# A change to a kernel

A Trainium2 kernel in Tile for eight cores. Each change is traced through the code before it is run; then its result is given, and at the end why.

## The inputs

From the reference program:

~~~python
D_MODEL = 2048
BATCH = 1
SEQ = 512
DEPTH = 1
N_META = 16
CHUNK = 64
N_HEADS_A = 8
HEAD_DIM_K = 128
HEAD_DIM_V = 128
QK_DIM = N_HEADS_A * HEAD_DIM_K
V_DIM = N_HEADS_A * HEAD_DIM_V
CONV_K = 4
POOL_WINDOWS = (2, 4, 8, 16)
N_POOL_GROUPS = 4
POOL_GROUP_DIM = 256
POOL_DIM = N_POOL_GROUPS * POOL_GROUP_DIM
FFN_DIM = -(-(8 * D_MODEL) // (3 * 256)) * 256
RMS_EPS = 1e-6
L2_EPS = 1e-6
IN_SIZES = (QK_DIM, QK_DIM, V_DIM, V_DIM, N_HEADS_A, N_HEADS_A, POOL_DIM, D_MODEL, D_MODEL)
IN_DIM = QK_DIM * 2 + V_DIM * 2 + N_HEADS_A * 2 + POOL_DIM + D_MODEL * 2
kernel_name = 'hybrid_gated_deltanet_multiscale_pool_block'
_drawn_inputs = setup_float32
def setup_float32(seed: int = 0) -> dict:
    key = jax.random.key(0)
    ks = jax.random.split(key, 20)
    f32 = jnp.float32
    nrm = lambda k, shape, scale: jax.random.normal(k, shape, f32) * scale
    gain = lambda k, shape: 1.0 + 0.02 * jax.random.normal(k, shape, f32)
    dt_init = jnp.exp(jax.random.uniform(ks[5], (DEPTH, N_HEADS_A), f32, np.log(1e-3), np.log(1e-1)))
    return {
        'x': nrm(ks[0], (BATCH, SEQ, D_MODEL), 1.0),
        'meta_tokens': nrm(ks[1], (N_META, D_MODEL), 1.0),
        'norm_mix_w': gain(ks[2], (DEPTH, D_MODEL)),
        'w_in': nrm(ks[3], (DEPTH, D_MODEL, IN_DIM), D_MODEL ** -0.5),
        'conv_w': nrm(ks[4], (DEPTH, CONV_K, 2 * QK_DIM + V_DIM), CONV_K ** -0.5),
        'a_log': jnp.log(jax.random.uniform(ks[6], (DEPTH, N_HEADS_A), f32, 1.0, 16.0)),
        'dt_bias': dt_init + jnp.log(-jnp.expm1(-dt_init)),
        'o_norm_w': gain(ks[7], (DEPTH, HEAD_DIM_V)),
        'w_proj_a': nrm(ks[8], (DEPTH, V_DIM, D_MODEL), V_DIM ** -0.5),
        'pool_w': nrm(ks[9], (DEPTH, N_POOL_GROUPS, POOL_GROUP_DIM, POOL_GROUP_DIM), POOL_GROUP_DIM ** -0.5),
        'pool_scale': gain(ks[10], (DEPTH, POOL_DIM)),
        'w_proj_b': nrm(ks[11], (DEPTH, POOL_DIM, D_MODEL), POOL_DIM ** -0.5),
        'w_out': nrm(ks[12], (DEPTH, D_MODEL, D_MODEL), D_MODEL ** -0.5),
        'norm_ffn_w': gain(ks[13], (DEPTH, D_MODEL)),
        'w_ffn_gate': nrm(ks[14], (DEPTH, D_MODEL, FFN_DIM), D_MODEL ** -0.5),
        'w_ffn_up': nrm(ks[15], (DEPTH, D_MODEL, FFN_DIM), D_MODEL ** -0.5),
        'w_ffn_down': nrm(ks[16], (DEPTH, FFN_DIM, D_MODEL), FFN_DIM ** -0.5),
        'norm_final_w': gain(ks[17], (D_MODEL,)),
    }
def setup_float32(seed=0):
    import zlib
    import numpy as np
    out = dict(_drawn_inputs(seed))
    spreads = {}
    factors = {'norm_mix_w': 3.821,
     'o_norm_w': 27.66,
     'pool_scale': 22.708,
     'norm_ffn_w': 14.935,
     'norm_final_w': 7.997}
    for name, (base, spread) in spreads.items():
        noise = np.random.default_rng([zlib.crc32(name.encode()), seed]).standard_normal(out[name].shape)
        drawn = base * np.exp(spread * noise) if base else spread * noise
        out[name] = __import__('jax').numpy.asarray(drawn.astype(out[name].dtype))
    for name, factor in factors.items():
        out[name] = (out[name] * factor).astype(out[name].dtype)
    return out
def setup_inputs():
    return {k: jnp.asarray(v).astype(jnp.bfloat16) for k, v in setup_float32(0).items()}
~~~

## The kernel

This version passes the check below. Parts that the changes do not touch are left out, as marked.

~~~python
import numpy as np
import ml_dtypes
import concourse.bass as bass
from concourse import mybir
BF = mybir.dt.bfloat16
F32 = mybir.dt.float32
OP = mybir.AluOpType
AF = mybir.ActivationFunctionType
ET = mybir.EngineType
GROUPS = [list(range(8))]
C3 = ("core_a", "core_b", "hbm")
def input_shard_spec():
    return {
        "x": (None, C3, None),
        "a_log": (None, C3),
        "dt_bias": (None, C3),
        "w_proj_a": (None, None, C3),
        "w_proj_b": (None, None, C3),
        "w_out": (None, None, C3),
        "pool_w": (None, ("core_a", "core_b"), None, "hbm"),
        "pool_scale": (None, C3),
        "norm_ffn_w": (None, C3),
        "norm_final_w": (C3,),
        "w_ffn_gate": (None, None, C3),
        "w_ffn_up": (None, None, C3),
        "w_ffn_down": (None, None, C3),
    }
def _consts():
    bf = ml_dtypes.bfloat16
    i = np.arange(128)[:, None]
    j = np.arange(128)[None, :]
    ident = (i == j).astype(np.float32)
    masks = []
    for l in range(7):
        b = 1 << l
        masks.append(((i // (2 * b) == j // (2 * b)) & ((i // b) % 2 == 1) & ((j // b) % 2 == 0)).astype(np.float32))
    up = (i <= j).astype(np.float32)
    mt = np.where(i <= j, 0.0, -1e30).astype(np.float32)
    ms = np.where(j < i, 0.0, 1e30).astype(np.float32)
    cb = np.stack([ident, np.ones((128, 128), np.float32)] + masks + [mt, ms], axis=1).astype(bf)
    cf = np.stack([up, mt, ms, ident, np.ones((128, 128), np.float32)], axis=1).astype(np.float32)
    pw = np.zeros((4, 128, 3, 128), np.float32)
    s = np.arange(128)[:, None]
    t = np.arange(128)[None, :]
    for g in range(4):
        win = 2 << g
        pw[g, :, 0] = ((s <= t) & (t - s < win)) / win - (s == t)
        pw[g, :, 1] = ((t + 128 - s) < win) / win
        sm = np.arange(16)[:, None]
        pw[g, :16, 2] = ((t + 16 - sm) < win) / win
    return cb, cf, pw.astype(bf)
def _spec():
    t = {}
    def a(name, shape, dt, b, d):
        t[name] = (shape, dt, b, d)
    a("cb", [11, 128], BF, 0, 9)
    a("cf", [5, 128], F32, 0, 8)
    a("epst", [4], F32, 0, 9)
    a("xm", [2048], BF, 0, 3)
    a("sq", [2048], BF, 0, 1)
    a("ss", [4], F32, 0, 1)
    a("wn", [16], BF, 0, 1)
    a("warm", [512], BF, 0, 1)
    a("wnr", [128], BF, 0, 0)
    a("of32", [128], F32, 0, 1)
    a("diagf", [64], F32, 0, 1)
    a("rsb", [64], F32, 0, 1)
    a("rbx", [8, 64], F32, 0, 5)
    a("rt", [4], F32, 0, 3)
    a("rtj", [128], F32, 0, 3)
    a("zr", [512], BF, 4, 4)
    a("diag", [16], BF, 0, 1)
    a("hm", [16, 16], BF, 0, 4)
    for j in range(4):
        a(f"hx{j}", [4, 64], BF, 0, 1)
        a(f"hn{j}", [8, 4, 64], BF, 0, 5)
        a(f"hc{j}", [4, 8, 64], BF, 1, 2)
    a("xg", [8, 256], BF, 0, 4)
    a("w_k", [16, 128], BF, 0, 2)
    a("w_q", [16, 128], BF, 0, 2)
    a("w_v", [16, 128], BF, 0, 4)
    a("w_vp", [16, 144], BF, 0, 2)
    a("cw", [3, 4], BF, 0, 4)
    a("dg", [12, 128], BF, 1, 4)
    a("w_z", [16, 128], BF, 1, 4)
    a("w_g0", [16, 256], BF, 0, 1)
    a("w_g1", [16, 256], BF, 2, 5)
# ... lines 88 to 108 left out
    a("vm", [128], BF, 2, 5)
    a("pS", [4, 128], BF, 1, 3)
    a("pm", [128], BF, 1, 3)
    a("ab", [5, 2], F32, 0, 3)
    a("sk", [528], BF, 2, 3)
    a("sqq", [512], BF, 2, 5)
    for n in ("af",):
        a(n, [2], F32, 1, 3)
    a("nega", [1], F32, 1, 3)
    for n in ("t1", "t2", "gg", "beta", "gc", "gl", "eg", "ekd", "egl", "beg", "nke", "r2", "br2", "rr"):
        a(n, [5], F32, 1, 5)
    a("gB", [5, 128], F32, 1, 2)
    a("dT", [4, 128], F32, 2, 2)
    a("dS", [4, 128], F32, 2, 2)
    a("gbs", [4, 128], F32, 2, 2)
# ... lines 124 to 161 left out
    for h in range(2):
# ... lines 163 to 177 left out
        a(f"sst{h}", [2], F32, 7, 8)
        a(f"st{h}", [8, 2], F32, 6, 8)
        a(f"rs{h}", [2], F32, 8, 8)
        a(f"dgr{h}", [2, 128], F32, 8, 8)
        a(f"rbc{h}", [256], F32, 8, 8)
        a(f"tail{h}", [8, 256], BF, 6, 9)
        a(f"tt{h}", [4, 256], BF, 8, 9)
        for i in range(5):
            a(f"act{h}{i}", [8, 256], BF, 6, 9)
    for i in range(3):
        a(f"gs{i}", [256], F32, 8, 8)
        a(f"sg{i}", [256], BF, 8, 8)
        a(f"us{i}", [256], BF, 8, 8)
        a(f"ac{i}", [256], BF, 8, 8)
    for n in range(4):
        a(f"fs{n}", [258], BF, 9, 9)
# ... lines 194 to 199 left out
def _pack(spec):
    size = {n: -(-int(np.prod(s)) * (4 if dt == F32 else 2) // 32) * 32 for n, (s, dt, b, d) in spec.items()}
    off = {}
    for n in sorted(spec, key=lambda n: (-size[n], spec[n][2])):
# ... lines 204 to 210 left out
        off[n] = p
    return off, size, max(off[n] + size[n] for n in off)
def kernel(tc, ins, outs):
    nc = tc.nc
    out = outs[0]
    cb_np, cf_np, pw_np = _consts()
    cb_d = nc.inline_tensor(cb_np, name="cbconst")
    cf_d = nc.inline_tensor(cf_np, name="cfconst")
    pw_d = nc.inline_tensor(pw_np, name="pwconst")
    V, S, P, G, SY = nc.vector, nc.scalar, nc.tensor, nc.gpsimd, nc.sync
    SYNC = mybir.DependencyInfo(mybir.DependencyClass.Sync, mybir.DependencyReason.DATA)
# ... lines 222 to 228 left out
    ):
        tiles = {}
        def T(name, parts=128):
            if name not in tiles:
                shape, dt, b, d = spec[name]
                tiles[name] = pool.tile([parts] + shape, dt, offset=offs_[name], name="t_" + name)
            return tiles[name]
        def ps(shape, tag, dt=F32):
            nb = {"a": 3, "b": 2, "c": 2, "d": 1}[tag]
            return psum.tile(shape, dt, tag=tag, bufs=nb, name="ps" + tag)
        def mm(o, l, r, st, sp):
            return P.matmul(o, lhsT=l, rhs=r, start=st, stop=sp)
        def after(inst, dep):
            tc.add_manual_dep(inst.ins, dep.ins.name, SYNC, reason="queue order")
            return inst
        xm = T("xm", 80)
        cb, cf, wn = T("cb"), T("cf"), T("wn")
        ident, ones = cb[:, 0, :], cb[:, 1, :]
        sq, ss, hm, xg = T("sq", 80), T("ss", 80), T("hm"), T("xg", 64)
        diag, diagf, rsb, rbx, of32 = T("diag", 80), T("diagf", 64), T("rsb"), T("rbx"), T("of32", 64)
        hx = [T(f"hx{j}") for j in range(4)]
        hn = [T(f"hn{j}") for j in range(4)]
        SY.dma_start(out=xm[0:64], in_=ins["x"][0])
        cc1 = tc.collective(replica_groups=GROUPS, shared_outs=[t[:] for t in hn] + [xg[:], rbx[:]], sems=6, stream="hn")
        cc = cc1.__enter__()
        wnr = T("wnr", 16)
        S.dma_start(out=cb[:, 0:2], in_=cb_d[:, 0:2, :])
        S.dma_start(out=wnr[:], in_=ins["norm_mix_w"][0].rearrange("(k p) -> k p", p=128))
        S.preload_act_table_set("natural_log_exp_and_others")
        warm = T("warm")
        V.memset(warm[:], 0.0)
        def warmup(n):
            pwm = ps([128, 512], "b")
            for _ in range(n):
                mm(pwm[:], warm[:, 0:128], warm[:], True, True)
        pid = SY.partition_id()
        vpid = V.partition_id()
        win = ins["w_in"][0].rearrange("(k p) n -> p k n", p=128)
        def wload(dst, col, n, ks=slice(0, 16)):
            return SY.dma_start(out=dst, in_=win[:, ks, bass.ds(pid * n + col, n)])
        w_g = [T("w_g0"), T("w_g1")]
        wload(w_g[0][:, 0:8], 5136 + 2048, 256, slice(0, 8))
        SY.dma_start(out=xm[64:80], in_=ins["meta_tokens"][:, :])
        epst = T("epst")
        for i, v in enumerate([1e-6, 1.28e-10, 1.0]):
            G.memset(epst[:, i:i + 1], v)
        G.memset(of32[:], 1.0)
        e6, eq, e1 = epst[:, 0:1], epst[:, 1:2], epst[:, 2:3]
        gpid = G.partition_id()
        pre = {}
        for nm in "kqv":
            pre[nm] = T("pre" + nm)
            G.memset(pre[nm][:, 0:3], 0.0)
        ab = T("ab")
        G.memset(ab[:], 0.0)
        warmup(6)
        pwn = ps([128, 16], "d", BF)
        P.transpose(pwn[:], wnr[:], cb[0:16, 0, 0:16])
        V.tensor_copy(wn[:], pwn[:])
        S.activation(sq[0:64], xm[0:64], AF.Square, accum_out=ss[0:64, 0:1])
        S.activation(ss[0:64, 1:2], ss[0:64, 0:1], AF.Ln, scale=1.0 / 2048, bias=e6[0:64])
        S.activation(ss[0:64, 1:2], ss[0:64, 1:2], AF.Exp, scale=-0.5)
        hx_i = []
        for j in range(4):
            pt = ps([128, 4, 64], "a", BF)
            for k in range(4):
                P.transpose(pt[:, k], xm[0:64, (4 * j + k) * 128:(4 * j + k + 1) * 128], cb[0:64, 0, 0:64])
            wv = wn[:, 4 * j:4 * j + 4].unsqueeze(2)
            hx_i.append(V.tensor_tensor(hx[j][:], pt[:], wv.to_broadcast([128, 4, 64]), op=OP.mult))
            cc.remote_dma_broadcast_einops(
                hn[j][:].rearrange("p r k t -> p r (k t)"), hx[j][:].rearrange("p k t -> p (k t)"),
                remote_sem=cc.sems[j], repeat="R p f -> S p R f")
        warmup(3)
        V.tensor_scalar(diagf[:], cb[0:64, 0, 0:64], ss[0:64, 1:2], None, op0=OP.mult)
        prs = ps([128, 64], "c")
        mm(prs[:], of32[:], diagf[:], True, True)
        V.tensor_copy(rsb[:], prs[:])
        cc.remote_dma_broadcast_einops(rbx[:], rsb[:], remote_sem=cc.sems[5], repeat="R p f -> S p R f")
        warmup(2)
        cc.remote_dma_broadcast_einops(xg[:], xm[0:64, :], remote_sem=cc.sems[4], rearrange="R p (S c) -> S p R c")
        cc.wait_inc(cc.sems[4], 16, acquire=[xg[:]])
        for j in range(4):
            cc.wait_inc(cc.sems[j], 16, acquire=[hn[j][:]])
        cc.wait_inc(cc.sems[5], 16, acquire=[rbx[:]])
        rb = rbx[:].rearrange("p r t -> p (r t)")
        cc1.__exit__(None, None, None)
        S.activation(sq[64:80], xm[64:80], AF.Square, accum_out=ss[64:80, 0:1])
        S.activation(ss[64:80, 1:2], ss[64:80, 0:1], AF.Ln, scale=1.0 / 2048, bias=e6[64:80])
        S.activation(ss[64:80, 1:2], ss[64:80, 1:2], AF.Exp, scale=-0.5)
        V.tensor_scalar(diag[64:80], cb[64:80, 0, 64:80], ss[64:80, 1:2], None, op0=OP.mult)
        def hnk(kt):
            return hn[kt // 4][:, :, kt % 4, :]
        w_k, w_q, w_v, w_vp, w_z = T("w_k"), T("w_q"), T("w_v"), T("w_vp"), T("w_z")
        adt, pwc, cw = T("adt"), T("pwc"), T("cw")
        after(wload(w_g[0][:, 8:16], 5136 + 2048, 256, slice(8, 16)), hx_i[1])
        for s in range(3):
            i = SY.dma_start(
                out=cw[:, s], in_=ins["conv_w"][0][:, bass.ds(pid * 128 + s * 1024, 128)].rearrange("j c -> c j"))
            if s == 0:
                after(i, hx_i[3])
        SY.dma_start(out=w_vp[:, :, 128:144], in_=win[:, :, 4096:4112])
        wload(w_vp[:, :, 0:128], 4112, 128)
        SY.dma_start(out=cf[:, 0:1], in_=cf_d[:, 0:1, :])
        SY.dma_start(out=adt[:, 0:1], in_=ins["a_log"][0:1, :].partition_broadcast(128).rearrange("p a b -> p (a b)"))
        SY.dma_start(out=adt[:, 1:2], in_=ins["dt_bias"][0:1, :].partition_broadcast(128).rearrange("p a b -> p (a b)"))
        wload(w_k[:], 1024, 128)
        SY.dma_start(out=cb[:, 2:11], in_=cb_d[:, 2:11, :])
        SY.dma_start(out=pwc[:], in_=pw_d[bass.ds(pid // 2, 1)].rearrange("o p a b -> (o p) a b"))
        wload(w_q[:], 0, 128)
        wload(w_v[:], 2048, 128)
        hc = [T(f"hc{j}") for j in range(4)]
        tg = T("tg")
        dg = T("dg")
        def mkdg(s):
            for j in range(4):
                V.tensor_scalar(dg[:, s * 4 + j], ident, cw[:, s, j:j + 1], None, op0=OP.mult)
        pga = [ps([128, 512], "a"), ps([128, 512], "a")]
        for j in range(4):
            for i in range(2):
                for kt in range(4 * j, 4 * j + 4):
                    mm(pga[i][:], w_g[0][:, kt, 128 * i:128 * i + 128], hnk(kt), kt == 0, kt == 15)
            V.tensor_copy(hc[j][:], hn[j][:].rearrange("p r k t -> p k r t"))
            if j == 2:
                for s in (1, 0, 2):
                    mkdg(s)
        for i in range(2):
            V.tensor_tensor(tg[:, i], pga[i][:], rb, op=OP.mult)
        pmt = ps([128, 16, 16], "d")
        for kt in range(16):
            mm(pmt[:, kt], xm[64:80, kt * 128:kt * 128 + 128], diag[64:80], True, True)
        V.tensor_tensor(hm[:], pmt[:], wn[:].unsqueeze(2).to_broadcast([128, 16, 16]), op=OP.mult)
        rt, rtj = T("rt"), T("rtj")
        pS, pm = T("pS"), T("pm", 16)
        pps = [ps([128, 2, 144], "b"), ps([128, 2, 144], "b")]
        for c in range(4):
            for kt in range(16):
                stt = hc[kt // 4][:, kt % 4, 2 * c:2 * c + 2].rearrange("p r t -> p (r t)")
                mm(pps[c // 2][:, c % 2], stt, w_vp[:, kt], kt == 0, kt == 15)
            if c == 1:
                for i in range(4):
                    V.scalar_tensor_tensor(rtj[:], rb[:, 128 * i:128 * i + 128], 1.0, ident, op0=OP.mult, op1=OP.mult,
                                           accum_out=rt[:, i:i + 1])
            if c % 2:
                for i in (c - 1, c):
                    V.tensor_scalar(ab[:, i], pps[c // 2][:, i % 2, bass.ds(vpid + 128, 2, step=8)], rt[:, i:i + 1], None, op0=OP.mult)
        ppm = ps([16, 144], "d")
        for kt in range(16):
            mm(ppm[:], hm[:, kt], w_vp[:, kt], kt == 0, kt == 15)
        V.tensor_copy(ab[0:16, 4], ppm[:, bass.ds(vpid + 128, 2, step=8)])
        V.tensor_copy(pm[:], ppm[:, 0:128])
        af, nega = T("af"), T("nega")
        V.tensor_copy(af[:], adt[:])
        S.activation(nega[:], af[:, 0:1], AF.Exp)
        t1, t2, gg, beta = T("t1"), T("t2"), T("gg"), T("beta")
        V.tensor_scalar(t1[:], ab[:, :, 1], af[:, 1:2], None, op0=OP.add)
        S.activation(t2[:], t1[:], AF.Abs)
        S.activation(t2[:], t2[:], AF.Exp, scale=-1.0)
        S.activation(t2[:], t2[:], AF.Ln, bias=1.0)
        V.scalar_tensor_tensor(t1[:], t1[:], 0.0, t2[:], op0=OP.max, op1=OP.add)
        V.tensor_scalar(gg[:], t1[:], nega[:], -1.0, op0=OP.mult, op1=OP.mult)
        S.activation(beta[:], ab[:, :, 0], AF.Exp, scale=-1.0)
        for i in range(4):
            S.activation(pS[:, i], pps[i // 2][:, i % 2, 0:128], AF.Copy, scale=rt[:, i:i + 1])
        gB = T("gB")
        V.tensor_copy(gB[:], gg[:].unsqueeze(2).to_broadcast([128, 5, 128]))
        V.tensor_scalar(beta[:], beta[:], 1.0, None, op0=OP.add)
        V.reciprocal(beta[:], beta[:])
        pmeta = ps([128, 5, 16], "d")
        def part(p, w, j):
            for kt in range(4 * j, 4 * j + 4):
                r = mm(p[:], w[:, kt], hnk(kt), kt == 0, kt == 15)
            return r
        def meta(i, w):
            for kt in range(16):
                mm(pmeta[:, i], w[:, kt], hm[:, kt], kt == 0, kt == 15)
        pk = ps([128, 512], "a")
        for j in range(3):
            part(pk, w_k, j)
        pgc = ps([128, 512], "c")
        mm(pgc[:, 0:5], cf[:, 0], gg[:], True, True)
        mm(pgc[:, 128:144], gB[0:16, 4], cf[0:16, 0, 0:16], True, True)
        pgb = ps([128, 4, 128], "c")
        for c in range(4):
            mm(pgb[:, c], gB[:, c], cf[:, 0], True, True)
        gc, gl = T("gc"), T("gl")
        V.tensor_copy(gc[:], pgc[:, 0:5])
        V.tensor_copy(gl[:, 0:4], pgb[:, :, 127])
        V.tensor_copy(gl[:, 4:5], pgc[:, 143:144])
        gbs = T("gbs")
        S.copy(gbs[:], pgb[:])
        dT, dS, dSm = T("dT"), T("dS"), T("dSm", 16)
        V.scalar_tensor_tensor(dSm[:], pgc[0:16, 128:144], gc[0:16, 4:5], cb[0:16, 10, 0:16], op0=OP.subtract, op1=OP.add)
        for c in range(4):
            V.scalar_tensor_tensor(dS[:, c], pgb[:, c], gc[:, c:c + 1], cb[:, 10], op0=OP.subtract, op1=OP.add)
        G.tensor_tensor(dT[:], gbs[:], gc[:, 0:4].unsqueeze(2).to_broadcast([128, 4, 128]), op=OP.subtract)
        G.tensor_tensor(dT[:], dT[:], cb[:, 9:10].to_broadcast([128, 4, 128]), op=OP.add)
# ... lines 425 to 452 left out
        cc = cc2.__enter__()
        cc.remote_dma_broadcast_einops(pall[:], pooled[:], remote_sem=cc.sems[0], repeat="R p f -> S p R f")
        cc.wait_inc(cc.sems[0], 16, acquire=[pall[:]])
        after(wload(w_z[:], 3072, 128), k_last)
        pq = ps([128, 512], "a")
# ... lines 458 to 476 left out
        after(wload(w_g[1][:], 5136, 256), q_last)
        after(SY.dma_start(out=poolw[:], in_=ins["pool_w"][0, 0].rearrange("(k p) n -> p k n", p=128)), q_last)
        SY.dma_start(out=pscale[:], in_=ins["pool_scale"][0].rearrange("(p o) -> p o", o=1))
        SY.dma_start(out=onw[:], in_=ins["o_norm_w"][0].rearrange("(p o) -> p o", o=1))
        SY.dma_start(out=nfw[:], in_=ins["norm_ffn_w"][0].rearrange("(k p) -> p k", p=128))
        SY.dma_start(out=wfin[:], in_=ins["norm_final_w"][:].partition_broadcast(128))
        w_a, w_b, w_o = T("w_a"), T("w_b"), T("w_o")
        SY.dma_start(out=w_b[:], in_=ins["w_proj_b"][0].rearrange("(k p) n -> p k n", p=128))
        SY.dma_start(out=w_a[:], in_=ins["w_proj_a"][0].rearrange("(k p) n -> p k n", p=128))
        SY.dma_start(out=w_o[:], in_=ins["w_out"][0].rearrange("(k p) n -> p k n", p=128))
        SY.dma_start(out=cf[:, 3:5], in_=cf_d[:, 3:5, :])
        A, Am = T("A"), T("Am", 16)
        kx = [kT[:, 16 + 128 * c:144 + 128 * c] for c in range(4)]
        pgr = ps([128, 4, 128], "b")
        for c in range(4):
            mm(pgr[:, c], kx[c], kx[c], True, True)
        pgrm = ps([128, 512], "c")
        mm(pgrm[0:16, 0:16], kT[:, 0:16], kT[:, 0:16], True, True)
        for c in range(4):
            mm(pgrm[:, 16 + c:17 + c], sk[:, 16 + 128 * c:144 + 128 * c], ones[:, 0:1], True, True)
        mm(pgrm[0:16, 20:21], sk[:, 0:16], ones[:, 0:1], True, True)
        nke, r2, br2, rr = T("nke"), T("r2"), T("br2"), T("rr")
# ... lines 499 to 510 left out
        def offmask(l, eng):
            t = T(f"off{l % 4}")
            eng.tensor_tensor(t[:], A[:], cb[:, 2 + l:3 + l, :].to_broadcast([128, 4, 128]), op=OP.mult)
            return t
        def offmask_m(l):
            t = T(f"offm{l}", 16)
            G.tensor_tensor(t[:], Am[:].unsqueeze(1), cb[0:16, 2 + l:3 + l, 0:16], op=OP.mult)
            return t
# ... lines 519 to 533 left out
        raw = []
        def fill(n):
            for _ in range(n):
                if queue:
                    queue.pop(0)()
        def add(f, *a):
            queue.append(lambda: f(*a))
        hold = {}
        def evac_q():
            V.tensor_tensor(pre["q"][:, 19:531], pq[:], rb, op=OP.mult)
            V.tensor_copy(pre["q"][:, 3:19], pmeta[:, 1])
        def conv_q(j):
            if j == 0:
                hold["cq"] = ps([128, 512], "a")
            mm(hold["cq"][:], dg[:, j], pre["q"][:, 16 + j:528 + j], j == 0, j == 3)
            if j == 3:
                S.activation(qT[:], hold["cq"][:], AF.Silu)
                S.activation(sqq[:], qT[:], AF.Square, scale=0.128)
                V.tensor_tensor(qd[:], qT[:], egb[:], op=OP.mult)
        def unit_v(kt):
            if kt == 0:
                hold["v"] = ps([128, 512], "a")
            mm(hold["v"][:], w_v[:, kt], hnk(kt), kt == 0, kt == 15)
            if kt == 15:
                meta(2, w_v)
                V.tensor_tensor(pre["v"][:, 19:531], hold["v"][:], rb, op=OP.mult)
                V.tensor_copy(pre["v"][:, 3:19], pmeta[:, 2])
        def conv_v(c):
            if c == 0:
                hold["cv"] = ps([128, 4, 128], "a")
            for j in range(4):
                mm(hold["cv"][:, c], pre["v"][:, 16 + 128 * c + j:144 + 128 * c + j], dg[:, 8 + j], j == 0, j == 3)
            if c == 3:
                S.activation(vt[:], hold["cv"][:], AF.Silu)
                V.tensor_tensor(vb[:], vt[:], rr[:, 0:4].unsqueeze(2).to_broadcast([128, 4, 128]), op=OP.mult)
        def unit_vm():
            pvm = ps([128, 512], "a")
            for j in range(4):
                mm(pvm[0:16, 0:128], pre["v"][:, j:16 + j], dg[:, 8 + j], j == 0, j == 3)
            S.activation(vm[:], pvm[0:16, 0:128], AF.Silu)
            V.tensor_scalar(vbm[:], vm[:], rr[0:16, 4:5], None, op0=OP.mult)
        def unit_zb():
            V.tensor_copy(psf[:], pscale[:])
            V.tensor_copy(nff[:], nfw[:])
            pzb = ps([128, 512], "a")
            for k in range(2):
                mm(pzb[:], poolw[:, k], pair[:, k], k == 0, k == 1)
            V.tensor_scalar(zb[:], pzb[:], psf[:], None, op0=OP.mult)
            cc.remote_dma_broadcast_einops(zball[:], zb[:], remote_sem=cc.sems[1], repeat="R p f -> S p R f")
            cc.wait_inc(cc.sems[1], 16, acquire=[zball[:]])
        def unit_z(kt):
            if kt == 0:
                hold["z"] = ps([128, 512], "a")
            mm(hold["z"][:], w_z[:, kt], hnk(kt), kt == 0, kt == 15)
            if kt == 15:
                assert table[0] == "silu"
                V.tensor_tensor(zr[:], hold["z"][:], rb, op=OP.mult)
                S.activation(zs[:], zr[:], AF.Silu)
                V.tensor_scalar(zw[:], zs[:], onw[:], None, op0=OP.mult)
        def unit_g(i, kt):
            if kt == 0:
                hold["g"] = ps([128, 512], "a")
            mm(hold["g"][:], w_g[1][:, kt, 128 * i:128 * i + 128], hnk(kt), kt == 0, kt == 15)
            if kt == 15:
                V.tensor_tensor(tg[:, 2 + i], hold["g"][:], rb, op=OP.mult)
                if table[0] == "silu":
                    S.activation(tg[:, 2 + i], tg[:, 2 + i], AF.Tanh, scale=0.5)
                else:
                    raw.append(2 + i)
        ybp = {}
        def unit_y(h, ct, r):
            if ct == 0 and r == 0:
                ybp[h] = ps([128, 2, 256], "a")
            mm(ybp[h][:, ct], w_b[:, r, 128 * ct:128 * ct + 128], zball[:, r, 256 * h:256 * h + 256], r == 0, r == 7)
            if ct == 1 and r == 7:
                V.scalar_tensor_tensor(m2[h][:], tg[:, 0:2, 256 * h:256 * h + 256], 1.0, ybp[h][:], op0=OP.add, op1=OP.mult)
        xT = T("xT")
        def unit_xt():
            ptx = ps([128, 2, 512], "a", BF)
            for r in range(8):
                for ct in range(2):
                    P.transpose(ptx[:, ct, 64 * r:64 * r + 64], xg[:, r, 128 * ct:128 * ct + 128], cb[0:64, 0, 0:64])
            S.copy(xT[:], ptx[:])
        for kt in range(16):
# ... lines 618 to 622 left out
        for kt in range(16):
# ... lines 624 to 637 left out
        def ibc(n, p):
            return cb[0:p, 0:1, 0:p].to_broadcast([p, n, p])
        def xstep(l, o, RT, n, p, tag, nm):
            px = ps([p, n, p], tag)
            for c in range(n):
                mm(px[:, c], o[c], cb[0:p, 0, 0:p] if l == 0 else RT[:, 0, c], True, True)
            X = T(f"X{nm}{l % 2}", p) if l else None
            if l:
                if p == 16:
                    V.tensor_copy(X[:], px[:])
                else:
                    S.copy(X[:], px[:])
            return px, X
# ... lines 651 to 664 left out
        RT = [None, None]
# ... lines 666 to 713 left out
        for hf in range(2):
# ... lines 715 to 747 left out
        for hf in range(2):
            cc.wait_inc(cc.sems[2 + hf], 16, acquire=[oall[hf][:]])
        cc2.__exit__(None, None, None)
        S.preload_act_table_set("silu_and_others")
# ... lines 752 to 756 left out
        tail = [T(f"tail{h}", 64) for h in range(2)]
        cc3 = tc.collective(replica_groups=GROUPS, shared_outs=[t[:] for h in range(2) for t in mall[h]], sems=4,
                            stream="mrg")
        cc = cc3.__enter__()
        for hf in range(2):
# ... lines 762 to 778 left out
        for hf in range(2):
            for ct in range(2):
                cc.wait_inc(cc.sems[2 * hf + ct], 16, acquire=[mall[hf][ct][:]])
        cc3.__exit__(None, None, None)
        gsrc = ins["w_ffn_gate"][0].rearrange("(k p) n -> p k n", p=128)
# ... lines 784 to 786 left out
        def paced(inst, lag=2):
            if len(chain) >= lag:
                after(inst, chain[-lag])
            chain.append(inst)
# ... lines 791 to 801 left out
        cc = cc4.__enter__()
        def sumsq(hf):
            hs = T(f"hs{hf}")
            pst = ps([128, 2], "d")
            for t in range(2):
                for ct in range(2):
                    mm(pst[:, t:t + 1], hs[:, ct, 128 * t:128 * t + 128], cb[:, 1, 0:1], ct == 0, ct == 1)
            sst = T(f"sst{hf}")
            V.tensor_copy(sst[:], pst[:])
            cc.remote_dma_broadcast_einops(st[hf][:], sst[:], remote_sem=cc.sems[4 + hf], repeat="R p f -> S p R f")
            G.tensor_copy(h2b[hf][:], T(f"h2{hf}")[:])
        for hf in range(2):
# ... lines 814 to 829 left out
        for hf in range(2):
            for ct in range(2):
                cc.wait_inc(cc.sems[2 * hf + ct], 16, acquire=[hall[hf][ct][:]])
        cc.wait_inc(cc.sems[4], 16, acquire=[st[0][:]])
        rbc = [T(f"rbc{h}") for h in range(2)]
        t2t = [T(f"tt{h}") for h in range(2)]
        def rstd(hf):
            rs, dgr = T(f"rs{hf}"), T(f"dgr{hf}")
            V.tensor_reduce(rs[:], st[hf][:].rearrange("p r t -> p t r"), axis=mybir.AxisListType.X, op=OP.add)
            S.activation(rs[:], rs[:], AF.Ln, scale=1.0 / 2048, bias=e6)
            S.activation(rs[:], rs[:], AF.Exp, scale=-0.5)
            for t in range(2):
                V.tensor_scalar(dgr[:, t], cf[:, 3], rs[:, t:t + 1], None, op0=OP.mult)
        def rstd2(hf):
            dgr = T(f"dgr{hf}")
            prb = ps([128, 2, 128], "d")
            for t in range(2):
                mm(prb[:, t], cf[:, 4], dgr[:, t], True, True)
            V.tensor_copy(rbc[hf][:], prb[:].rearrange("p a b -> p (a b)"))
        def wdload(dep):
            dsrc = ins["w_ffn_down"][0]
            for r in range(8):
                i = SY.dma_start(out=w_d[:, r], in_=dsrc[r * 704:r * 704 + 640, :].rearrange("(i p) n -> p i n", p=128))
                if r == 0:
                    after(i, dep)
            dtl = dsrc.rearrange("(r x) n -> x r n", x=704)
            SY.dma_start(out=w_dt[0:64], in_=dtl[640:704, 0::2, :])
            SY.dma_start(out=w_dt[64:128], in_=dtl[640:704, 1::2, :])
        korder = [2 * r + c for c in range(2) for r in range(8)]
        def gu(dst, hf, c0):
            for n, k in enumerate(korder):
                i = mm(dst, w_gu[k // 4][:, k % 4, c0:c0 + 128], hall[hf][k % 2][:, k // 2], n == 0, n == 15)
            return i
        cnt = [0]
        def temps():
            i = cnt[0] % 3
            cnt[0] += 1
            return [T(f"{n}{i}") for n in ("gs", "sg", "us", "ac")]
        rstd(0)
        for hf in range(2):
            ptl = ps([128, 256], "a")
            tl_last = gu(ptl[:], hf, 640)
            if hf == 0:
                wdload(tl_last)
                sumsq(1)
                cc.wait_inc(cc.sems[5], 16, acquire=[st[1][:]])
                rstd2(0)
                rstd(1)
                S.preload_act_table_set("silu_and_others")
            gs, sg, us, ac = temps()
            V.tensor_tensor(gs[0:64], ptl[0:64], rbc[hf][0:64], op=OP.mult)
            S.activation(sg[0:64], gs[0:64], AF.Silu)
            V.tensor_tensor(us[0:64], ptl[64:128], rbc[hf][64:128], op=OP.mult)
            V.tensor_tensor(ac[0:64], us[0:64], sg[0:64], op=OP.mult)
            s0 = 6 + 6 * hf
            cc.remote_dma_broadcast_einops(tail[hf][:], ac[0:64, :], remote_sem=cc.sems[s0], repeat="R p f -> S p R f")
            for i in range(5):
                pg = ps([128, 2, 256], "a")
                gu(pg[:, 0], hf, 128 * i)
                gu(pg[:, 1], hf, 768 + 128 * i)
                if hf == 0 and i == 3:
                    rstd2(1)
                if i == 2:
                    cc.wait_inc(cc.sems[s0], 16, acquire=[tail[hf][:]])
                    V.tensor_copy(t2t[hf][0:64], tail[hf][:, 0::2])
                    V.tensor_copy(t2t[hf][64:128], tail[hf][:, 1::2])
                gs, sg, us, ac = temps()
                V.tensor_tensor(gs[:], pg[:, 0], rbc[hf][:], op=OP.mult)
                S.activation(sg[:], gs[:], AF.Silu)
                V.tensor_tensor(us[:], pg[:, 1], rbc[hf][:], op=OP.mult)
                V.tensor_tensor(ac[:], us[:], sg[:], op=OP.mult)
                cc.remote_dma_broadcast_einops(act[hf][i][:], ac[:], remote_sem=cc.sems[s0 + 1 + i],
                                               repeat="R p f -> S p R f")
        for hf in range(2):
            s0 = 6 + 6 * hf
            for i in range(5):
                cc.wait_inc(cc.sems[s0 + 1 + i], 16, acquire=[act[hf][i][:]])
        cc4.__exit__(None, None, None)
        S.preload_act_table_set("natural_log_exp_and_others")
        fal = [T(f"fal{i}") for i in range(4)]
        cc5 = tc.collective(replica_groups=GROUPS, shared_outs=[t[:] for t in fal], sems=4, stream="fin")
        cc = cc5.__enter__()
        def final(n):
            rf = T(f"rf{n}")
            V.tensor_reduce(rf[:], fal[n][:, :, 256:258].bitcast(F32).rearrange("p r t -> p t r"),
                            axis=mybir.AxisListType.X, op=OP.add)
            S.activation(rf[:], rf[:], AF.Ln, scale=1.0 / 2048, bias=e6)
            S.activation(rf[:], rf[:], AF.Exp, scale=-0.5)
            ot = T(f"ot{n % 2}")
            V.tensor_scalar(ot[:], fal[n][:, :, 0:256], rf[:], None, op0=OP.mult)
            SY.dma_start(out=out[0, 128 * n:128 * n + 128, :], in_=ot[:].rearrange("p r c -> p (r c)"))
        for hf in range(2):
            for t in range(2):
# ... lines 923 to 935 left out
                cc.remote_dma_broadcast_einops(fal[n][:].bitcast(F32), fs[:].bitcast(F32), remote_sem=cc.sems[n],
                                               repeat="R p f -> S p R f")
                cc.wait_inc(cc.sems[n], 16, acquire=[fal[n][:]])
                if n >= 1:
                    final(n - 1)
# ... lines 941 to 943 left out
~~~

## The check

Each version is built for the chip and then run in the instruction-level simulator with its race detector on. The run must end, and the outputs must be finite and agree with the reference within bounds. A version can fail by a data race, a semaphore race, a deadlock, NaN or inf, wrong values, a read of memory that it has not written, or a refusal by the build. The simulator fills memory that was never written with NaN and refuses most reads of bytes that still belong to an earlier tile. Tile gives a tile its slot at its first write; tiles of one tag take their slots in the order in which the code first writes them, while other ready work may be reordered; a deadlock over slots is found when the kernel is built.

## Change 1, to the kernel above

~~~diff
--- before.py
+++ after.py
@@ -8,6 +8,8 @@
 AF = mybir.ActivationFunctionType
 ET = mybir.EngineType
 GROUPS = [list(range(8))]
+KS = (2, 4, 4, 4, 2)
+KT = [(j, k) for j, n in enumerate(KS) for k in range(n)]
 C3 = ("core_a", "core_b", "hbm")
 def input_shard_spec():
     return {
@@ -37,8 +39,7 @@
     up = (i <= j).astype(np.float32)
     mt = np.where(i <= j, 0.0, -1e30).astype(np.float32)
     ms = np.where(j < i, 0.0, 1e30).astype(np.float32)
-    cb = np.stack([ident, np.ones((128, 128), np.float32)] + masks + [mt, ms], axis=1).astype(bf)
-    cf = np.stack([up, mt, ms, ident, np.ones((128, 128), np.float32)], axis=1).astype(np.float32)
+    cb = np.stack([ident, np.ones((128, 128), np.float32)] + masks + [mt, ms, up], axis=1).astype(bf)
     pw = np.zeros((4, 128, 3, 128), np.float32)
     s = np.arange(128)[:, None]
     t = np.arange(128)[None, :]
@@ -48,13 +49,12 @@
         pw[g, :, 1] = ((t + 128 - s) < win) / win
         sm = np.arange(16)[:, None]
         pw[g, :16, 2] = ((t + 16 - sm) < win) / win
-    return cb, cf, pw.astype(bf)
+    return cb, pw.astype(bf)
 def _spec():
     t = {}
     def a(name, shape, dt, b, d):
         t[name] = (shape, dt, b, d)
-    a("cb", [11, 128], BF, 0, 9)
-    a("cf", [5, 128], F32, 0, 8)
+    a("cb", [12, 128], BF, 0, 9)
     a("epst", [4], F32, 0, 9)
     a("xm", [2048], BF, 0, 3)
     a("sq", [2048], BF, 0, 1)
@@ -71,10 +71,11 @@
     a("zr", [512], BF, 4, 4)
     a("diag", [16], BF, 0, 1)
     a("hm", [16, 16], BF, 0, 4)
-    for j in range(4):
-        a(f"hx{j}", [4, 64], BF, 0, 1)
-        a(f"hn{j}", [8, 4, 64], BF, 0, 5)
-        a(f"hc{j}", [4, 8, 64], BF, 1, 2)
+    for j, n in enumerate(KS):
+        a(f"hx{j}", [n, 64], BF, 0, 1)
+        a(f"hn{j}", [8, n, 64], BF, 0, 5)
+        a(f"hc{j}", [n, 8, 64], BF, 1, 2)
+    a("id64", [64], BF, 0, 1)
     a("xg", [8, 256], BF, 0, 4)
     a("w_k", [16, 128], BF, 0, 2)
     a("w_q", [16, 128], BF, 0, 2)
@@ -117,7 +118,9 @@
     a("nega", [1], F32, 1, 3)
     for n in ("t1", "t2", "gg", "beta", "gc", "gl", "eg", "ekd", "egl", "beg", "nke", "r2", "br2", "rr"):
         a(n, [5], F32, 1, 5)
-    a("gB", [5, 128], F32, 1, 2)
+    a("gB", [2, 5, 128], BF, 1, 2)
+    a("gh", [2, 5], BF, 1, 2)
+    a("gf", [5], F32, 1, 2)
     a("dT", [4, 128], F32, 2, 2)
     a("dS", [4, 128], F32, 2, 2)
     a("gbs", [4, 128], F32, 2, 2)
@@ -178,7 +181,10 @@
         a(f"sst{h}", [2], F32, 7, 8)
         a(f"st{h}", [8, 2], F32, 6, 8)
         a(f"rs{h}", [2], F32, 8, 8)
-        a(f"dgr{h}", [2, 128], F32, 8, 8)
+        a(f"dgr{h}", [2, 2, 128], BF, 8, 8)
+        a(f"rsh{h}", [2], BF, 8, 8)
+        a(f"rsf{h}", [2], F32, 8, 8)
+        a(f"rsl{h}", [2], F32, 8, 8)
         a(f"rbc{h}", [256], F32, 8, 8)
         a(f"tail{h}", [8, 256], BF, 6, 9)
         a(f"tt{h}", [4, 256], BF, 8, 9)
@@ -213,9 +219,8 @@
 def kernel(tc, ins, outs):
     nc = tc.nc
     out = outs[0]
-    cb_np, cf_np, pw_np = _consts()
+    cb_np, pw_np = _consts()
     cb_d = nc.inline_tensor(cb_np, name="cbconst")
-    cf_d = nc.inline_tensor(cf_np, name="cfconst")
     pw_d = nc.inline_tensor(pw_np, name="pwconst")
     V, S, P, G, SY = nc.vector, nc.scalar, nc.tensor, nc.gpsimd, nc.sync
     SYNC = mybir.DependencyInfo(mybir.DependencyClass.Sync, mybir.DependencyReason.DATA)
@@ -242,18 +247,25 @@
             tc.add_manual_dep(inst.ins, dep.ins.name, SYNC, reason="queue order")
             return inst
         xm = T("xm", 80)
-        cb, cf, wn = T("cb"), T("cf"), T("wn")
+        cb, wn = T("cb"), T("wn")
         ident, ones = cb[:, 0, :], cb[:, 1, :]
         sq, ss, hm, xg = T("sq", 80), T("ss", 80), T("hm"), T("xg", 64)
         diag, diagf, rsb, rbx, of32 = T("diag", 80), T("diagf", 64), T("rsb"), T("rbx"), T("of32", 64)
-        hx = [T(f"hx{j}") for j in range(4)]
-        hn = [T(f"hn{j}") for j in range(4)]
+        hx = [T(f"hx{j}") for j in range(len(KS))]
+        hn = [T(f"hn{j}") for j in range(len(KS))]
         SY.dma_start(out=xm[0:64], in_=ins["x"][0])
-        cc1 = tc.collective(replica_groups=GROUPS, shared_outs=[t[:] for t in hn] + [xg[:], rbx[:]], sems=6, stream="hn")
+        cc1 = tc.collective(replica_groups=GROUPS, shared_outs=[t[:] for t in hn] + [xg[:], rbx[:]], sems=7, stream="hn")
         cc = cc1.__enter__()
         wnr = T("wnr", 16)
+        win = ins["w_in"][0].rearrange("(k p) n -> p k n", p=128)
+        w_vp = T("w_vp")
+        S.dma_start(out=wnr[:], in_=ins["norm_mix_w"][0].rearrange("(k p) -> k p", p=128))
         S.dma_start(out=cb[:, 0:2], in_=cb_d[:, 0:2, :])
-        S.dma_start(out=wnr[:], in_=ins["norm_mix_w"][0].rearrange("(k p) -> k p", p=128))
+        S.dma_start(out=w_vp[:, :, 128:144], in_=win[:, :, 4096:4112])
+        id64 = T("id64", 64)
+        G.memset(id64[:], 1.0)
+        G.affine_select(out=id64[:], in_=id64[:], pattern=[[-1, 64]], compare_op=OP.is_equal, fill=0.0, base=0,
+                        channel_multiplier=1)
         S.preload_act_table_set("natural_log_exp_and_others")
         warm = T("warm")
         V.memset(warm[:], 0.0)
@@ -263,12 +275,10 @@
                 mm(pwm[:], warm[:, 0:128], warm[:], True, True)
         pid = SY.partition_id()
         vpid = V.partition_id()
-        win = ins["w_in"][0].rearrange("(k p) n -> p k n", p=128)
         def wload(dst, col, n, ks=slice(0, 16)):
             return SY.dma_start(out=dst, in_=win[:, ks, bass.ds(pid * n + col, n)])
         w_g = [T("w_g0"), T("w_g1")]
         wload(w_g[0][:, 0:8], 5136 + 2048, 256, slice(0, 8))
-        SY.dma_start(out=xm[64:80], in_=ins["meta_tokens"][:, :])
         epst = T("epst")
         for i, v in enumerate([1e-6, 1.28e-10, 1.0]):
             G.memset(epst[:, i:i + 1], v)
@@ -281,35 +291,37 @@
             G.memset(pre[nm][:, 0:3], 0.0)
         ab = T("ab")
         G.memset(ab[:], 0.0)
-        warmup(6)
+        warmup(5)
         pwn = ps([128, 16], "d", BF)
-        P.transpose(pwn[:], wnr[:], cb[0:16, 0, 0:16])
+        P.transpose(pwn[:], wnr[:], id64[0:16, 0:16])
         V.tensor_copy(wn[:], pwn[:])
         S.activation(sq[0:64], xm[0:64], AF.Square, accum_out=ss[0:64, 0:1])
         S.activation(ss[0:64, 1:2], ss[0:64, 0:1], AF.Ln, scale=1.0 / 2048, bias=e6[0:64])
         S.activation(ss[0:64, 1:2], ss[0:64, 1:2], AF.Exp, scale=-0.5)
         hx_i = []
-        for j in range(4):
-            pt = ps([128, 4, 64], "a", BF)
-            for k in range(4):
-                P.transpose(pt[:, k], xm[0:64, (4 * j + k) * 128:(4 * j + k + 1) * 128], cb[0:64, 0, 0:64])
-            wv = wn[:, 4 * j:4 * j + 4].unsqueeze(2)
-            hx_i.append(V.tensor_tensor(hx[j][:], pt[:], wv.to_broadcast([128, 4, 64]), op=OP.mult))
+        k0 = 0
+        for j, n in enumerate(KS):
+            pt = ps([128, n, 64], "a" if j < 3 else "c", BF)
+            for k in range(n):
+                P.transpose(pt[:, k], xm[0:64, (k0 + k) * 128:(k0 + k + 1) * 128], id64[:])
+            wv = wn[:, k0:k0 + n].unsqueeze(2)
+            hx_i.append(V.tensor_tensor(hx[j][:], pt[:], wv.to_broadcast([128, n, 64]), op=OP.mult))
             cc.remote_dma_broadcast_einops(
                 hn[j][:].rearrange("p r k t -> p r (k t)"), hx[j][:].rearrange("p k t -> p (k t)"),
                 remote_sem=cc.sems[j], repeat="R p f -> S p R f")
+            k0 += n
         warmup(3)
-        V.tensor_scalar(diagf[:], cb[0:64, 0, 0:64], ss[0:64, 1:2], None, op0=OP.mult)
-        prs = ps([128, 64], "c")
+        V.tensor_scalar(diagf[:], id64[:], ss[0:64, 1:2], None, op0=OP.mult)
+        prs = ps([128, 64], "d")
         mm(prs[:], of32[:], diagf[:], True, True)
         V.tensor_copy(rsb[:], prs[:])
-        cc.remote_dma_broadcast_einops(rbx[:], rsb[:], remote_sem=cc.sems[5], repeat="R p f -> S p R f")
+        cc.remote_dma_broadcast_einops(rbx[:], rsb[:], remote_sem=cc.sems[6], repeat="R p f -> S p R f")
         warmup(2)
-        cc.remote_dma_broadcast_einops(xg[:], xm[0:64, :], remote_sem=cc.sems[4], rearrange="R p (S c) -> S p R c")
-        cc.wait_inc(cc.sems[4], 16, acquire=[xg[:]])
-        for j in range(4):
+        cc.remote_dma_broadcast_einops(xg[:], xm[0:64, :], remote_sem=cc.sems[5], rearrange="R p (S c) -> S p R c")
+        cc.wait_inc(cc.sems[5], 16, acquire=[xg[:]])
+        for j in range(len(KS)):
             cc.wait_inc(cc.sems[j], 16, acquire=[hn[j][:]])
-        cc.wait_inc(cc.sems[5], 16, acquire=[rbx[:]])
+        cc.wait_inc(cc.sems[6], 16, acquire=[rbx[:]])
         rb = rbx[:].rearrange("p r t -> p (r t)")
         cc1.__exit__(None, None, None)
         S.activation(sq[64:80], xm[64:80], AF.Square, accum_out=ss[64:80, 0:1])
@@ -317,60 +329,60 @@
         S.activation(ss[64:80, 1:2], ss[64:80, 1:2], AF.Exp, scale=-0.5)
         V.tensor_scalar(diag[64:80], cb[64:80, 0, 64:80], ss[64:80, 1:2], None, op0=OP.mult)
         def hnk(kt):
-            return hn[kt // 4][:, :, kt % 4, :]
-        w_k, w_q, w_v, w_vp, w_z = T("w_k"), T("w_q"), T("w_v"), T("w_vp"), T("w_z")
+            j, k = KT[kt]
+            return hn[j][:, :, k, :]
+        w_k, w_q, w_v, w_z = T("w_k"), T("w_q"), T("w_v"), T("w_z")
         adt, pwc, cw = T("adt"), T("pwc"), T("cw")
         after(wload(w_g[0][:, 8:16], 5136 + 2048, 256, slice(8, 16)), hx_i[1])
-        for s in range(3):
-            i = SY.dma_start(
-                out=cw[:, s], in_=ins["conv_w"][0][:, bass.ds(pid * 128 + s * 1024, 128)].rearrange("j c -> c j"))
-            if s == 0:
-                after(i, hx_i[3])
-        SY.dma_start(out=w_vp[:, :, 128:144], in_=win[:, :, 4096:4112])
-        wload(w_vp[:, :, 0:128], 4112, 128)
-        SY.dma_start(out=cf[:, 0:1], in_=cf_d[:, 0:1, :])
+        after(wload(w_vp[:, 0:8, 0:128], 4112, 128, slice(0, 8)), hx_i[-1])
+        wload(w_vp[:, 8:16, 0:128], 4112, 128, slice(8, 16))
+        SY.dma_start(out=xm[64:80], in_=ins["meta_tokens"][:, :])
         SY.dma_start(out=adt[:, 0:1], in_=ins["a_log"][0:1, :].partition_broadcast(128).rearrange("p a b -> p (a b)"))
         SY.dma_start(out=adt[:, 1:2], in_=ins["dt_bias"][0:1, :].partition_broadcast(128).rearrange("p a b -> p (a b)"))
         wload(w_k[:], 1024, 128)
-        SY.dma_start(out=cb[:, 2:11], in_=cb_d[:, 2:11, :])
+        SY.dma_start(out=cb[:, 2:12], in_=cb_d[:, 2:12, :])
+        for s in range(3):
+            SY.dma_start(
+                out=cw[:, s], in_=ins["conv_w"][0][:, bass.ds(pid * 128 + s * 1024, 128)].rearrange("j c -> c j"))
         SY.dma_start(out=pwc[:], in_=pw_d[bass.ds(pid // 2, 1)].rearrange("o p a b -> (o p) a b"))
         wload(w_q[:], 0, 128)
         wload(w_v[:], 2048, 128)
-        hc = [T(f"hc{j}") for j in range(4)]
+        hc = [T(f"hc{j}") for j in range(len(KS))]
         tg = T("tg")
         dg = T("dg")
         def mkdg(s):
             for j in range(4):
                 V.tensor_scalar(dg[:, s * 4 + j], ident, cw[:, s, j:j + 1], None, op0=OP.mult)
         pga = [ps([128, 512], "a"), ps([128, 512], "a")]
-        for j in range(4):
-            for i in range(2):
-                for kt in range(4 * j, 4 * j + 4):
-                    mm(pga[i][:], w_g[0][:, kt, 128 * i:128 * i + 128], hnk(kt), kt == 0, kt == 15)
+        kt = 0
+        for j, n in enumerate(KS):
+            for k in range(kt, kt + n):
+                for i in range(2):
+                    mm(pga[i][:], w_g[0][:, k, 128 * i:128 * i + 128], hnk(k), k == 0, k == 15)
+            kt += n
             V.tensor_copy(hc[j][:], hn[j][:].rearrange("p r k t -> p k r t"))
-            if j == 2:
-                for s in (1, 0, 2):
-                    mkdg(s)
+        rt, rtj = T("rt"), T("rtj")
+        pS, pm = T("pS"), T("pm", 16)
+        pps = [ps([128, 144], t) for t in "bbcc"]
+        def ptok(c, kt):
+            j, k = KT[kt]
+            mm(pps[c][:], hc[j][:, k, 2 * c:2 * c + 2].rearrange("p r t -> p (r t)"), w_vp[:, kt], kt == 0, kt == 15)
+        for c in range(4):
+            for kt in range(8):
+                ptok(c, kt)
         for i in range(2):
             V.tensor_tensor(tg[:, i], pga[i][:], rb, op=OP.mult)
+        for i in range(4):
+            V.scalar_tensor_tensor(rtj[:], rb[:, 128 * i:128 * i + 128], 1.0, ident, op0=OP.mult, op1=OP.mult,
+                                   accum_out=rt[:, i:i + 1])
         pmt = ps([128, 16, 16], "d")
         for kt in range(16):
             mm(pmt[:, kt], xm[64:80, kt * 128:kt * 128 + 128], diag[64:80], True, True)
         V.tensor_tensor(hm[:], pmt[:], wn[:].unsqueeze(2).to_broadcast([128, 16, 16]), op=OP.mult)
-        rt, rtj = T("rt"), T("rtj")
-        pS, pm = T("pS"), T("pm", 16)
-        pps = [ps([128, 2, 144], "b"), ps([128, 2, 144], "b")]
         for c in range(4):
-            for kt in range(16):
-                stt = hc[kt // 4][:, kt % 4, 2 * c:2 * c + 2].rearrange("p r t -> p (r t)")
-                mm(pps[c // 2][:, c % 2], stt, w_vp[:, kt], kt == 0, kt == 15)
-            if c == 1:
-                for i in range(4):
-                    V.scalar_tensor_tensor(rtj[:], rb[:, 128 * i:128 * i + 128], 1.0, ident, op0=OP.mult, op1=OP.mult,
-                                           accum_out=rt[:, i:i + 1])
-            if c % 2:
-                for i in (c - 1, c):
-                    V.tensor_scalar(ab[:, i], pps[c // 2][:, i % 2, bass.ds(vpid + 128, 2, step=8)], rt[:, i:i + 1], None, op0=OP.mult)
+            for kt in range(8, 16):
+                ptok(c, kt)
+            V.tensor_scalar(ab[:, c], pps[c][:, bass.ds(vpid + 128, 2, step=8)], rt[:, c:c + 1], None, op0=OP.mult)
         ppm = ps([16, 144], "d")
         for kt in range(16):
             mm(ppm[:], hm[:, kt], w_vp[:, kt], kt == 0, kt == 15)
@@ -388,9 +400,14 @@
         V.tensor_scalar(gg[:], t1[:], nega[:], -1.0, op0=OP.mult, op1=OP.mult)
         S.activation(beta[:], ab[:, :, 0], AF.Exp, scale=-1.0)
         for i in range(4):
-            S.activation(pS[:, i], pps[i // 2][:, i % 2, 0:128], AF.Copy, scale=rt[:, i:i + 1])
-        gB = T("gB")
-        V.tensor_copy(gB[:], gg[:].unsqueeze(2).to_broadcast([128, 5, 128]))
+            S.activation(pS[:, i], pps[i][:, 0:128], AF.Copy, scale=rt[:, i:i + 1])
+        gB, gh, gf = T("gB"), T("gh"), T("gf")
+        V.tensor_copy(gh[:, 0], gg[:])
+        V.tensor_copy(gf[:], gh[:, 0])
+        V.tensor_tensor(gh[:, 1], gg[:], gf[:], op=OP.subtract)
+        V.tensor_copy(gB[:], gh[:].unsqueeze(3).to_broadcast([128, 2, 5, 128]))
+        for s in (1, 0, 2):
+            mkdg(s)
         V.tensor_scalar(beta[:], beta[:], 1.0, None, op0=OP.add)
         V.reciprocal(beta[:], beta[:])
         pmeta = ps([128, 5, 16], "d")
@@ -405,11 +422,15 @@
         for j in range(3):
             part(pk, w_k, j)
         pgc = ps([128, 512], "c")
-        mm(pgc[:, 0:5], cf[:, 0], gg[:], True, True)
-        mm(pgc[:, 128:144], gB[0:16, 4], cf[0:16, 0, 0:16], True, True)
+        up = cb[:, 11]
+        for i in range(2):
+            mm(pgc[:, 0:5], up, gh[:, i], i == 0, i == 1)
+        for i in range(2):
+            mm(pgc[:, 128:144], gB[0:16, i, 4], up[0:16, 0:16], i == 0, i == 1)
         pgb = ps([128, 4, 128], "c")
         for c in range(4):
-            mm(pgb[:, c], gB[:, c], cf[:, 0], True, True)
+            for i in range(2):
+                mm(pgb[:, c], gB[:, i, c], up, i == 0, i == 1)
         gc, gl = T("gc"), T("gl")
         V.tensor_copy(gc[:], pgc[:, 0:5])
         V.tensor_copy(gl[:, 0:4], pgb[:, :, 127])
@@ -484,7 +505,6 @@
         SY.dma_start(out=w_b[:], in_=ins["w_proj_b"][0].rearrange("(k p) n -> p k n", p=128))
         SY.dma_start(out=w_a[:], in_=ins["w_proj_a"][0].rearrange("(k p) n -> p k n", p=128))
         SY.dma_start(out=w_o[:], in_=ins["w_out"][0].rearrange("(k p) n -> p k n", p=128))
-        SY.dma_start(out=cf[:, 3:5], in_=cf_d[:, 3:5, :])
         A, Am = T("A"), T("Am", 16)
         kx = [kT[:, 16 + 128 * c:144 + 128 * c] for c in range(4)]
         pgr = ps([128, 4, 128], "b")
@@ -838,13 +858,18 @@
             V.tensor_reduce(rs[:], st[hf][:].rearrange("p r t -> p t r"), axis=mybir.AxisListType.X, op=OP.add)
             S.activation(rs[:], rs[:], AF.Ln, scale=1.0 / 2048, bias=e6)
             S.activation(rs[:], rs[:], AF.Exp, scale=-0.5)
+            rsh, rsf, rsl = T(f"rsh{hf}"), T(f"rsf{hf}"), T(f"rsl{hf}")
+            V.tensor_copy(rsh[:], rs[:])
+            V.tensor_copy(rsf[:], rsh[:])
+            V.tensor_tensor(rsl[:], rs[:], rsf[:], op=OP.subtract)
             for t in range(2):
-                V.tensor_scalar(dgr[:, t], cf[:, 3], rs[:, t:t + 1], None, op0=OP.mult)
+                V.tensor_scalar(dgr[:, 0, t], ident, rsf[:, t:t + 1], None, op0=OP.mult)
+                V.tensor_scalar(dgr[:, 1, t], ident, rsl[:, t:t + 1], None, op0=OP.mult)
         def rstd2(hf):
             dgr = T(f"dgr{hf}")
             prb = ps([128, 2, 128], "d")
-            for t in range(2):
-                mm(prb[:, t], cf[:, 4], dgr[:, t], True, True)
+            for i in range(2):
+                mm(prb[:].rearrange("p a b -> p (a b)"), ones, dgr[:, i].rearrange("p a b -> p (a b)"), i == 0, i == 1)
             V.tensor_copy(rbc[hf][:], prb[:].rearrange("p a b -> p (a b)"))
         def wdload(dep):
             dsrc = ins["w_ffn_down"][0]
@@ -873,19 +898,22 @@
                 wdload(tl_last)
                 sumsq(1)
                 cc.wait_inc(cc.sems[5], 16, acquire=[st[1][:]])
-                rstd2(0)
-                rstd(1)
-                S.preload_act_table_set("silu_and_others")
-            gs, sg, us, ac = temps()
-            V.tensor_tensor(gs[0:64], ptl[0:64], rbc[hf][0:64], op=OP.mult)
-            S.activation(sg[0:64], gs[0:64], AF.Silu)
-            V.tensor_tensor(us[0:64], ptl[64:128], rbc[hf][64:128], op=OP.mult)
-            V.tensor_tensor(ac[0:64], us[0:64], sg[0:64], op=OP.mult)
             s0 = 6 + 6 * hf
-            cc.remote_dma_broadcast_einops(tail[hf][:], ac[0:64, :], remote_sem=cc.sems[s0], repeat="R p f -> S p R f")
             for i in range(5):
                 pg = ps([128, 2, 256], "a")
                 gu(pg[:, 0], hf, 128 * i)
+                if i == 0:
+                    if hf == 0:
+                        rstd2(0)
+                        rstd(1)
+                        S.preload_act_table_set("silu_and_others")
+                    gs, sg, us, ac = temps()
+                    V.tensor_tensor(gs[0:64], ptl[0:64], rbc[hf][0:64], op=OP.mult)
+                    S.activation(sg[0:64], gs[0:64], AF.Silu)
+                    V.tensor_tensor(us[0:64], ptl[64:128], rbc[hf][64:128], op=OP.mult)
+                    V.tensor_tensor(ac[0:64], us[0:64], sg[0:64], op=OP.mult)
+                    cc.remote_dma_broadcast_einops(tail[hf][:], ac[0:64, :], remote_sem=cc.sems[s0],
+                                                   repeat="R p f -> S p R f")
                 gu(pg[:, 1], hf, 768 + 128 * i)
                 if hf == 0 and i == 3:
                     rstd2(1)
~~~

### Trace

1. The diff, in order.
 - Constants: `KS = (2, 4, 4, 4, 2)` and the `KT` table; `up` becomes plane 11 of `cb`; `cf` and its DRAM constant go.
 - `_spec`: `cb` becomes [12,128]; `hx/hn/hc` become five tiles each; new `id64`, `gh`, `gf`, `rsh/rsf/rsl`; `gB` and `dgr` become bf16 pairs.
 - Prologue: `sems=7`; the `wnr` and `cb` loads swap; `w_vp[:, :, 128:144]` loads on the scalar queue; `id64` is built on GpSimd; the early `meta_tokens` load into `xm[64:80]` is deleted.
 - Transposes: five chunks, with `pt` on tag "a" for j<3 and otherwise on "c"; `prs` moves to "d"; semaphores are renumbered.
 - Loads: `w_vp` is split in halves; `meta_tokens` is loaded here; `conv_w` comes later; the `cf` load goes.
 - Projections: `pga` loops are interchanged; `pps` becomes four tiles on tags b,b,c,c, with halves kt 0..7 and 8..15; `mkdg` moves.
 - Decay sums use the hi/lo pair `gh`; `rstd` and `rstd2` use hi/lo `dgr`; the FFN tail work moves behind the first `gu`.

2. Chunk indices. The sum of `KS` is 16, so `KT` has 16 entries: KT[0]=(0,0), KT[2]=(1,0), KT[8]=(2,2), KT[15]=(4,1). In the transpose loop k0 is 0, 2, 6, 10, 14, and the last columns are 15*128..2048. In the `pga` loop kt advances 0→2→6→10→14→16, with start at k==0 and stop at k==15. `hnk(15)` is `hn[4][:, :, 1, :]`, inside n=2. This closes by the numbers.

3. Semaphores of cc1. Chunks use sems 0..4, `xg` uses 5 and `rbx` uses 6; the waits are on 5, `range(5)`, and 6. Each has one broadcast and one wait of 16, and seven are requested. No index is shared, so the renumbering closes.

4. PSUM slots. Tags a, b, c, d hold 3, 2, 2 and 1, eight banks. The `pt` tiles take a,a,a,c,c, each read by its `hx` multiply. `prs` takes d after `pwn` was copied to `wn`. `pps` takes b,b,c,c: the b slots were last used by warmups and the c slots by `pt` 3 and 4. `pgc` then needs c, freed when `S.activation(pS[:, i], pps[i]...)` and the `ab` read finish; both are written earlier and neither needs `pgc`. No slot cycle shows.

5. Can the interleaved groups clear each other's bits? The Trainium skill's PSUM page says a first matmul clears `has_written` over its whole bank in the quadrants written. `pps[c]` are four tiles, each in its own bank, and so are the two `pga` tiles; an open group is never joined by another start. In `pgc`, columns 0:5 finish both passes before 128:144 start, and only bits are cleared, not data. `pgb` finishes each c before the next. `prb` is one group over 256 columns. Closed.

6. Hi/lo operands. `gh[:, 0]` is bf16 of `gg`, `gf` its float copy, and `gh[:, 1]` the remainder. `gh[:].unsqueeze(3)` is [128,2,5,1], broadcast to [128,2,5,128], matching `gB`. Both matmul operands are bf16, and `up` is exactly 0 or 1. The relative error is about 2^-17 per `gg`, and `pgc` and `pgb` carry the same error. `dgr` likewise: `ident` times `rsf` is exact in bf16. Closed.

7. Who writes the new names? `cb[:, 2:12]` loads planes 2..11 before the `up` reads. `id64` is memset and then selected on the diagonal before the `wnr` transpose. `w_vp` columns 128:144 come from the scalar queue and 0:128 from two Sync loads, all written before `ptok`. `cw` is loaded before `mkdg`, whose new place precedes the printed `dg` reads; lines 425 to 452 are left out, but come after it.

8. Sync queue waits. `after(wload(w_vp[:, 0:8, 0:128], ...), hx_i[-1])` waits for the fifth multiply, which needs `wn`, a `pt` on c and `xm[0:64]`. `xm[0:64]` is the first Sync load and `wnr` is on the scalar queue, so nothing behind the wait is needed by it. No cycle.

9. The moved `meta_tokens` load. The question is whether every reader of `xm[64:80]` is still written after it. The only load of those rows is now `SY.dma_start(out=xm[64:80], in_=ins["meta_tokens"][:, :])`, after the `w_vp` loads and so after `def hnk`. Readers in text order:
 - `S.activation(sq[64:80], xm[64:80], AF.Square, accum_out=ss[64:80, 0:1])`, directly after `cc1.__exit__`.
 - the `pmt` matmuls with `xm[64:80, kt * 128:...]`, much later.
 The Square stands in unchanged context, above `def hnk`. The load formerly stood near the top and is deleted there. So the Square is now traced before the load.

10. Does anything else order the load before the Square? Dependencies follow the traced order: at the Square no write to rows 64..79 exists, so there is no read-after-write edge. The later DMA instead gets a write-after-read edge on the Square, which forces it after. The other write to the tile is `xm[0:64]` from `x`, which covers rows 0..63 only. No memset touches `xm`. The order is thus fixed on every schedule: the Square reads 16 rows of 2048 bf16 that nobody wrote.

11. What follows from it. `xm` already owns its slot from the `xm[0:64]` write, so this is the tile's own unwritten part. The fill is NaN, so if the read went through, `ss[64:80, 0:1]` would be NaN, then the Ln and Exp, then `diag[64:80]`, and through `pmt` also `hm`, `ppm` and the meta columns. The first event is the read itself.

12. The FFN tail. `ptl` stays live on "a" while `pg` of i=0 takes another of three slots. `rstd2(0)` takes d after `pst` is copied to `sst`, and `rbc[0]` is written before the `gs` multiply. `tail` is broadcast at i=0, before its wait at i=2. `rstd2(1)` still follows `rstd(1)`. Closed.

13. Space. `cf` frees 2560 bytes, `cb` grows by 256, and the other additions are small. `_pack` is partly left out; no total is formed.

14. Weighing. The chunking, semaphores, banks and hi/lo sums close. The one certain fault is the Square of the meta rows, traced ahead of their only load, on every schedule. The forecast is a read of never-written memory, with NaN as the alternative face of the same fault.

Verdict before the run: it reads memory that it has not written, or goes out of bounds (chance of passing: 3 in 100).

### Result

The version read memory that it had not written, or went out of bounds.

~~~text
concourse.bass_interp.WorkerFailure: Worker process crashed during simulation: 1 (exit code 1), 2 (exit code 1), 3 (exit code 1), 4 (exit code 1), 5 (exit code 1), 6 (exit code 1), 7 (exit code 1), 8 (exit code 1)
Worker 1 raised RuntimeError: Attempt to read data for sbuf tensor t_xm_102 (id: 6) accessed memory that's uninitialized
(The other workers' errors are in this exception's `raised`, and on stderr.)
~~~

## Trying a fix

Steps 9 and 10 found this: `t_xm_102` is `xm`, and the uninitialized bytes are `xm[64:80]`, read by the Square. The repair must trace the load before that read; moving the Square, Ln, Exp and `diag` lines behind the load keeps the intended load order.

~~~diff
--- before.py
+++ after.py
@@ -325,8 +325,4 @@
         rb = rbx[:].rearrange("p r t -> p (r t)")
         cc1.__exit__(None, None, None)
-        S.activation(sq[64:80], xm[64:80], AF.Square, accum_out=ss[64:80, 0:1])
-        S.activation(ss[64:80, 1:2], ss[64:80, 0:1], AF.Ln, scale=1.0 / 2048, bias=e6[64:80])
-        S.activation(ss[64:80, 1:2], ss[64:80, 1:2], AF.Exp, scale=-0.5)
-        V.tensor_scalar(diag[64:80], cb[64:80, 0, 64:80], ss[64:80, 1:2], None, op0=OP.mult)
         def hnk(kt):
             j, k = KT[kt]
@@ -338,4 +334,8 @@
         wload(w_vp[:, 8:16, 0:128], 4112, 128, slice(8, 16))
         SY.dma_start(out=xm[64:80], in_=ins["meta_tokens"][:, :])
+        S.activation(sq[64:80], xm[64:80], AF.Square, accum_out=ss[64:80, 0:1])
+        S.activation(ss[64:80, 1:2], ss[64:80, 0:1], AF.Ln, scale=1.0 / 2048, bias=e6[64:80])
+        S.activation(ss[64:80, 1:2], ss[64:80, 1:2], AF.Exp, scale=-0.5)
+        V.tensor_scalar(diag[64:80], cb[64:80, 0, 64:80], ss[64:80, 1:2], None, op0=OP.mult)
         SY.dma_start(out=adt[:, 0:1], in_=ins["a_log"][0:1, :].partition_broadcast(128).rearrange("p a b -> p (a b)"))
         SY.dma_start(out=adt[:, 1:2], in_=ins["dt_bias"][0:1, :].partition_broadcast(128).rearrange("p a b -> p (a b)"))
~~~

The Square then depends on the load that fills `xm[64:80]`, and `diag` is still written before the `pmt` matmuls. Between the old and the new place only `w_g0` and `w_vp` are written, both already begun, so no tile placement changes. The space total is unchanged. The first error ended the run early, so a fault in the chunked transposes, the hi/lo sums or the moved FFN tail could still show; their printed lines close. Chance of passing: 85 in 100.

The patched version passed the check.

The run confirms that the meta rows' load now comes before their Square and that the printed doubts close in the simulator; the patched version was not run on a chip. The patch cures the fault and gives up nothing of the change. Placing the load above the old Square would also mend it. "Only `w_g0` and `w_vp` are written" leaves out `xm[64:80]`, whose tile was also already begun.

## Why change 1 failed

Dependencies are taken from the order in which the code writes the accesses: of the writes to its bytes, a read waits only for those written above it, and a write below it waits for the read. This rule comes from how Tile records accesses. Before the change the early load near the top protected the Square.

A chip would be harmed too (not run): the Square would use whatever bytes SBUF held, and the wrong scale would pass through `diag` into `hm` and the meta-token columns.

The trace in hindsight. The forecast was right, and steps 9 and 10 decided it. Step 11 expected the read itself as the first event, which the message bears out.

Recounted, these figures hold: 16 `KT` entries, seven semaphores, eight PSUM banks, `cf` 2560 bytes against 256 for `cb`.

Step 7 leaned on left-out lines for later `dg` reads, and step 13 formed no total. The patched version keeps the chunks, banks, semaphores, hi/lo sums, the moved FFN tail and the Sync queue's wait on `hx_i[-1]`, so the doubts of steps 2 to 8, 12 and 13 are settled for the simulator only.

To carry over. When a load is moved later in a Tile kernel, list every reader of those rows in written order, unchanged context lines included, and check that each still stands after the load; a reader left above it gets no wait and forces the load behind it.
